# SBUF layout reordered onto 2 KiB boundaries with new overlays, and the opening of layer 0 rescheduled on PE and ScalarE

A Trainium2 kernel in raw Bass, reviewed for correctness before it was run.

## The reference

~~~python
import math
import jax, jax.numpy as jnp
from jax import lax
import numpy as np
D_MODEL = 1024
BATCH = 1
SEQ = 512
DEPTH = 2
CHUNK = 64
Q_BLOCK = 128
CONV_K = 4
EPS = 1e-6
GLA_HEADS = 4
GLA_DK = 64
GLA_DV = 128
GLA_QK = GLA_HEADS * GLA_DK
GLA_WIDTH = GLA_HEADS * GLA_DV
GLA_GATE_RANK = 16
GLA_GATE_TEMP = 16.0
DIFF_HEADS = 4
DIFF_DH = 64
DIFF_DV = 2 * DIFF_DH
DIFF_QK = DIFF_HEADS * 2 * DIFF_DH
DIFF_WIDTH = DIFF_HEADS * DIFF_DV
MIX_WIDTH = GLA_WIDTH + DIFF_WIDTH
GLA_CONV_WIDTH = 2 * GLA_QK + GLA_WIDTH
SPLIT_SIZES = (GLA_QK, GLA_QK, GLA_WIDTH, GLA_GATE_RANK, GLA_WIDTH,
               DIFF_QK, DIFF_QK, DIFF_WIDTH, DIFF_WIDTH)
IN_WIDTH = 2 * GLA_QK + 2 * GLA_WIDTH + GLA_GATE_RANK + 2 * DIFF_QK + 2 * DIFF_WIDTH
def rms_norm(x, g):
    xf = x.astype(jnp.float32)
    y = xf * lax.rsqrt(jnp.mean(xf * xf, axis=-1, keepdims=True) + EPS)
    return (y * g.astype(jnp.float32)).astype(x.dtype)
def split_columns(p):
    idx = np.cumsum(np.array(SPLIT_SIZES))[:-1].tolist()
    return jnp.split(p, idx, axis=-1)
def causal_depthwise_conv(u, w):
    S = u.shape[1]
    up = jnp.pad(u, ((0, 0), (CONV_K - 1, 0), (0, 0)))
    out = up[:, 0:S] * w[0]
    for j in range(1, CONV_K):
        out = out + up[:, j:j + S] * w[j]
    return out
def gla_branch(q, k, v, glr, z, w_gk, b_gk, g_out):
    B, S, _ = q.shape
    nc = S // CHUNK
    f32 = jnp.float32
    q = q.astype(f32).reshape(B, nc, CHUNK, GLA_HEADS, GLA_DK) * (GLA_DK ** -0.5)
    k = k.astype(f32).reshape(B, nc, CHUNK, GLA_HEADS, GLA_DK)
    v = v.astype(f32).reshape(B, nc, CHUNK, GLA_HEADS, GLA_DV)
    log_a = jax.nn.log_sigmoid((glr @ w_gk + b_gk).astype(f32)) / GLA_GATE_TEMP
    log_a = log_a.reshape(B, nc, CHUNK, GLA_HEADS, GLA_DK)
    b = jnp.cumsum(log_a, axis=2)
    b_end = b[:, :, -1]
    k_dec = k * jnp.exp(b_end[:, :, None] - b)
    u = jnp.einsum('bnchk,bnchv->nbhkv', k_dec, v)
    a = jnp.exp(b_end).transpose(1, 0, 2, 3)
    def step(state, inp):
        a_c, u_c = inp
        state = a_c[..., None] * state + u_c
        return state, state
    s0 = jnp.zeros((B, GLA_HEADS, GLA_DK, GLA_DV), f32)
    _, states = lax.scan(step, s0, (a, u))
    o = jnp.einsum('bnchk,nbhkv->bnchv', q, states)
    o = rms_norm(o, g_out).reshape(B, S, GLA_WIDTH)
    return o * jax.nn.silu(z.astype(f32))
def diff_branch(q, k, v, z, qn_g, kn_g, lam, lam_init, g_out):
    B, S, _ = q.shape
    f32 = jnp.float32
    q = rms_norm(q.reshape(B, S, DIFF_HEADS, 2, DIFF_DH), qn_g) * (DIFF_DH ** -0.5)
    k = rms_norm(k.reshape(B, S, DIFF_HEADS, 2, DIFF_DH), kn_g)
    v = v.astype(f32).reshape(B, S, DIFF_HEADS, DIFF_DV)
    key_chunk = jnp.arange(S) // CHUNK
    nb = S // Q_BLOCK
    qb = q.reshape(B, nb, Q_BLOCK, DIFF_HEADS, 2, DIFF_DH).transpose(1, 0, 2, 3, 4, 5)
    q_chunk = key_chunk.reshape(nb, Q_BLOCK)
    def block(args):
        qi, qc = args
        s = jnp.einsum('bqhmd,bkhmd->bhmqk', qi, k).astype(f32)
        mask = key_chunk[None, :] <= qc[:, None]
        s = jnp.where(mask, s, -jnp.inf)
        p = jax.nn.softmax(s, axis=-1)
        attn = p[:, :, 0] - lam * p[:, :, 1]
        return jnp.einsum('bhqk,bkhe->bqhe', attn, v)
    o = lax.map(block, (qb, q_chunk))
    o = o.transpose(1, 0, 2, 3, 4).reshape(B, S, DIFF_HEADS, DIFF_DV)
    o = rms_norm(o, g_out) * (1.0 - lam_init)
    return o.reshape(B, S, DIFF_WIDTH) * jax.nn.silu(z.astype(f32))
def first_inputs(seed: int = 0) -> dict:
    key = jax.random.key(seed)
    ks = jax.random.split(key, 18)
    f32 = jnp.float32
    L, D = DEPTH, D_MODEL
    n = lambda k, s, sc: (jax.random.normal(k, s, f32) * sc)
    return {
        "x": n(ks[0], (BATCH, SEQ, D), 1.0),
        "c": n(ks[1], (BATCH, D), 1.0),
        "w_ada": n(ks[2], (L, D, 3 * D), 0.5 * D ** -0.5),
        "b_ada": n(ks[3], (L, 3 * D), 0.02),
        "norm_g": 1.0 + n(ks[4], (L, D), 0.02),
        "w_in": n(ks[5], (L, D, IN_WIDTH), D ** -0.5),
        "conv_w": n(ks[6], (L, CONV_K, GLA_CONV_WIDTH), CONV_K ** -0.5),
        "w_gk": n(ks[7], (L, GLA_GATE_RANK, GLA_QK), GLA_GATE_RANK ** -0.5),
        "b_gk": n(ks[8], (L, GLA_QK), 0.1),
        "gla_norm_g": 1.0 + n(ks[9], (L, GLA_DV), 0.02),
        "qn_g": 1.0 + n(ks[10], (L, DIFF_DH), 0.02),
        "kn_g": 1.0 + n(ks[11], (L, DIFF_DH), 0.02),
        "lam_q1": n(ks[12], (L, DIFF_DH), 0.1),
        "lam_k1": n(ks[13], (L, DIFF_DH), 0.1),
        "lam_q2": n(ks[14], (L, DIFF_DH), 0.1),
        "lam_k2": n(ks[15], (L, DIFF_DH), 0.1),
        "diff_norm_g": 1.0 + n(ks[16], (L, DIFF_DV), 0.02),
        "w_out": n(ks[17], (L, MIX_WIDTH, D), MIX_WIDTH ** -0.5),
    }
def first_block(x, c, w_ada, b_ada, norm_g, w_in, conv_w, w_gk, b_gk, gla_norm_g,
              qn_g, kn_g, lam_q1, lam_k1, lam_q2, lam_k2, diff_norm_g, w_out):
    f32 = jnp.float32
    c_act = jax.nn.silu(c)
    for l in range(DEPTH):
        mod = c_act @ w_ada[l] + b_ada[l]
        shift, scale, gate = jnp.split(mod, 3, axis=-1)
        h = rms_norm(x, norm_g[l]) * (1.0 + scale[:, None]) + shift[:, None]
        proj = h @ w_in[l]
        gq, gk, gv, glr, gz, dq, dk, dv, dz = split_columns(proj)
        gqkv = jax.nn.silu(causal_depthwise_conv(jnp.concatenate([gq, gk, gv], axis=-1), conv_w[l]))
        gq, gk, gv = jnp.split(gqkv, [GLA_QK, 2 * GLA_QK], axis=-1)
        o_gla = gla_branch(gq, gk, gv, glr, gz, w_gk[l], b_gk[l], gla_norm_g[l])
        lam_init = 0.8 - 0.6 * math.exp(-0.3 * l)
        lam = (jnp.exp(jnp.sum(lam_q1[l].astype(f32) * lam_k1[l].astype(f32)))
               - jnp.exp(jnp.sum(lam_q2[l].astype(f32) * lam_k2[l].astype(f32))) + lam_init)
        o_diff = diff_branch(dq, dk, dv, dz, qn_g[l], kn_g[l], lam, lam_init, diff_norm_g[l])
        y = jnp.concatenate([o_gla, o_diff], axis=-1).astype(x.dtype) @ w_out[l]
        x = x + gate[:, None] * y
    return x
DEPTH_2 = 1
CHUNK_2 = 128
A_WIDTH = D_MODEL
A_HEADS = 8
A_HEAD_DIM = A_WIDTH // A_HEADS
B_WIDTH = D_MODEL
B_GROUPS = 16
B_GROUP_DIM = B_WIDTH // B_GROUPS
CONV_WIDTH = 3
D_FF = ((8 * D_MODEL // 3 + 127) // 128) * 128
N_IN = 2 * A_WIDTH + 3 * B_WIDTH + 2 * D_MODEL
def rmsnorm(x, g):
    x32 = x.astype(jnp.float32)
    y = x32 * lax.rsqrt(jnp.mean(x32 * x32, axis=-1, keepdims=True) + EPS)
    return y.astype(x.dtype) * g
def swiglu(h, w_in, w_out):
    gate, up = jnp.split(h @ w_in, 2, axis=-1)
    return (jax.nn.silu(gate) * up) @ w_out
def spatial_gating(u, v, norm_g, w_s, b_s):
    bsz, s, _ = v.shape
    v = rmsnorm(v, norm_g)
    v = v.reshape(bsz, s // CHUNK_2, CHUNK_2, A_HEADS, A_HEAD_DIM)
    v = jnp.einsum('hqp,bcphd->bcqhd', w_s, v) + b_s.T[None, None, :, :, None]
    return u * v.reshape(bsz, s, A_WIDTH)
def short_conv(t, w):
    s = t.shape[1]
    pad = CONV_WIDTH // 2
    tp = jnp.pad(t, ((0, 0), (pad, CONV_WIDTH - 1 - pad), (0, 0)))
    out = w[0] * tp[:, 0:s]
    for k in range(1, CONV_WIDTH):
        out = out + w[k] * tp[:, k:k + s]
    return out
def hybrid_mixer(h, w_in, sgu_norm, sgu_w, sgu_b, conv_w, w_proj_a, w_proj_b, w_out):
    z = h @ w_in
    za, zb, zg = jnp.split(z, [2 * A_WIDTH, 2 * A_WIDTH + 3 * B_WIDTH], axis=-1)
    u, v = jnp.split(jax.nn.gelu(za), 2, axis=-1)
    y_a = spatial_gating(u, v, sgu_norm, sgu_w, sgu_b) @ w_proj_a
    gate_b, gate_c, xb = jnp.split(zb, 3, axis=-1)
    y_b = (gate_b * short_conv(gate_c * xb, conv_w)) @ w_proj_b
    g_a, g_b = jnp.split(zg, 2, axis=-1)
    merged = jax.nn.sigmoid(g_a) * y_a + jax.nn.sigmoid(g_b) * y_b
    return merged @ w_out
def second_inputs(seed: int = 0) -> dict:
    key = jax.random.key(seed)
    ks = jax.random.split(key, 20)
    f32 = jnp.float32
    def nrm(k, shape, scale):
        return jax.random.normal(k, shape, f32) * scale
    def gain(k, shape):
        return 1.0 + 0.05 * jax.random.normal(k, shape, f32)
    return {
        "x": nrm(ks[0], (BATCH, SEQ, D_MODEL), 1.0),
        "ffn1_norm": gain(ks[1], (DEPTH_2, D_MODEL)),
        "ffn1_w_in": nrm(ks[2], (DEPTH_2, D_MODEL, 2 * D_FF), D_MODEL ** -0.5),
        "ffn1_w_out": nrm(ks[3], (DEPTH_2, D_FF, D_MODEL), D_FF ** -0.5),
        "mix_norm": gain(ks[4], (DEPTH_2, D_MODEL)),
        "w_in": nrm(ks[5], (DEPTH_2, D_MODEL, N_IN), D_MODEL ** -0.5),
        "sgu_norm": gain(ks[6], (DEPTH_2, A_WIDTH)),
        "sgu_w": nrm(ks[7], (DEPTH_2, A_HEADS, CHUNK_2, CHUNK_2), CHUNK_2 ** -0.5),
        "sgu_b": gain(ks[8], (DEPTH_2, A_HEADS, CHUNK_2)),
        "conv_w": nrm(ks[9], (DEPTH_2, CONV_WIDTH, B_WIDTH), CONV_WIDTH ** -0.5),
        "w_proj_a": nrm(ks[10], (DEPTH_2, A_WIDTH, D_MODEL), A_WIDTH ** -0.5),
        "w_proj_b": nrm(ks[11], (DEPTH_2, B_WIDTH, D_MODEL), B_WIDTH ** -0.5),
        "w_out": nrm(ks[12], (DEPTH_2, D_MODEL, D_MODEL), D_MODEL ** -0.5),
        "ffn2_norm": gain(ks[13], (DEPTH_2, D_MODEL)),
        "ffn2_w_in": nrm(ks[14], (DEPTH_2, D_MODEL, 2 * D_FF), D_MODEL ** -0.5),
        "ffn2_w_out": nrm(ks[15], (DEPTH_2, D_FF, D_MODEL), D_FF ** -0.5),
        "final_norm": gain(ks[16], (D_MODEL,)),
    }
def second_block(x, ffn1_norm, ffn1_w_in, ffn1_w_out, mix_norm, w_in, sgu_norm, sgu_w,
              sgu_b, conv_w, w_proj_a, w_proj_b, w_out, ffn2_norm, ffn2_w_in,
              ffn2_w_out, final_norm):
    for l in range(DEPTH_2):
        x = x + 0.5 * swiglu(rmsnorm(x, ffn1_norm[l]), ffn1_w_in[l], ffn1_w_out[l])
        x = x + hybrid_mixer(rmsnorm(x, mix_norm[l]), w_in[l], sgu_norm[l], sgu_w[l],
                             sgu_b[l], conv_w[l], w_proj_a[l], w_proj_b[l], w_out[l])
        x = x + 0.5 * swiglu(rmsnorm(x, ffn2_norm[l]), ffn2_w_in[l], ffn2_w_out[l])
    return rmsnorm(x, final_norm)
def setup_inputs(seed=0):
    out = dict(first_inputs(seed))
    for name, value in second_inputs(seed + 1).items():
        if name != "x":
            out[name + "_2"] = value
    return out
def reference(
    x, c, w_ada, b_ada, norm_g, w_in, conv_w, w_gk, b_gk, gla_norm_g, qn_g, kn_g, lam_q1,
    lam_k1, lam_q2, lam_k2, diff_norm_g, w_out, ffn1_norm_2, ffn1_w_in_2, ffn1_w_out_2,
    mix_norm_2, w_in_2, sgu_norm_2, sgu_w_2, sgu_b_2, conv_w_2, w_proj_a_2, w_proj_b_2, w_out_2,
    ffn2_norm_2, ffn2_w_in_2, ffn2_w_out_2, final_norm_2,
):
    x = first_block(
        x, c, w_ada, b_ada, norm_g, w_in, conv_w, w_gk, b_gk, gla_norm_g, qn_g, kn_g, lam_q1,
        lam_k1, lam_q2, lam_k2, diff_norm_g, w_out,
    )
    return second_block(
        x, ffn1_norm_2, ffn1_w_in_2, ffn1_w_out_2, mix_norm_2, w_in_2, sgu_norm_2, sgu_w_2,
        sgu_b_2, conv_w_2, w_proj_a_2, w_proj_b_2, w_out_2, ffn2_norm_2, ffn2_w_in_2,
        ffn2_w_out_2, final_norm_2,
    )
_drawn_inputs = setup_inputs
def setup_inputs(seed=0):
    import zlib
    import numpy as np
    out = dict(_drawn_inputs(seed))
    spreads = {}
    factors = {'norm_g': 7.128,
     'w_gk': 3.165,
     'b_gk': 8.0,
     'gla_norm_g': 8.0,
     'qn_g': 8.0,
     'kn_g': 8.0,
     'lam_q1': 5.909,
     'lam_k1': 4.574,
     'lam_q2': 4.798,
     'lam_k2': 6.183,
     'diff_norm_g': 8.0,
     'sgu_norm_2': 200.0,
     'sgu_b_2': 200.0,
     'ffn2_norm_2': 83.912,
     'ffn1_norm_2': 8.0,
     'ffn1_w_in_2': 2.867,
     'ffn1_w_out_2': 2.875,
     'mix_norm_2': 5.925}
    for name, (base, spread) in spreads.items():
        noise = np.random.default_rng([zlib.crc32(name.encode()), seed]).standard_normal(out[name].shape)
        drawn = base * np.exp(spread * noise) if base else spread * noise
        out[name] = __import__('jax').numpy.asarray(drawn.astype(out[name].dtype))
    for name, factor in factors.items():
        out[name] = (out[name] * factor).astype(out[name].dtype)
    return out
~~~

## The kernel before

This version passed the check below.

Parts that the change does not touch are left out, as marked.

~~~python
import math
from contextlib import ExitStack
import numpy as np
import concourse.bass as bass
import concourse.mybir as mybir
F32 = mybir.dt.float32
F32R = mybir.dt.float32r
ALU = mybir.AluOpType
ACT = mybir.ActivationFunctionType
AX_X = mybir.AxisListType.X
P = 128
D = 1024
S = 512
KT = D // P
TB = S // P
EPS = 1e-6
LAYERS = 2
CHUNK = 64
NCH = S // CHUNK
HEADS = 4
DK = 64
RANK = 16
CONV_K = 4
GLA_QK = 256
WIDTH = 512
D_FF = 2816
FT = D_FF // P
FH = FT // 2
CW = 16 * P
FW = FH * P
NEG = -1.0e30
L_CONV, L_Q, L_K, L_V, L_Z, L_OUT = 4, 2, 2, 2, 4, 4
L_UNITS = L_Q + L_K + L_V + L_CONV + L_Z + L_OUT
M_V, M_U, M_CX, M_GB, M_MERGE, M_OUT = 4, 4, 8, 4, 16, 4
M_UNITS = M_V + M_U + M_CX + M_GB + M_MERGE + M_OUT
FFN_UNITS = FT + KT
FFN_CHUNKS = FT + 2 * KT
UNIT0 = {"layer0": 0, "layer1": L_UNITS, "ffn1": 2 * L_UNITS}
UNIT0["mixer"] = UNIT0["ffn1"] + FFN_UNITS
UNIT0["ffn2"] = UNIT0["mixer"] + M_UNITS
CHUNK0 = {"layer0": 0, "layer1": L_UNITS, "ffn1": 2 * L_UNITS}
CHUNK0["mixer"] = CHUNK0["ffn1"] + FFN_CHUNKS
CHUNK0["ffn2"] = CHUNK0["mixer"] + M_UNITS
STEPS = HEADS * TB
ALIGN = 128
LATE_SETS = (((0, 2 * D, 2 * D + D), (1, 0, D)), ((1, D, 2 * D),))
LATE_COLS = (2 * D, D)
ADA_LATE = len(LATE_SETS) * KT
LATE_BUFS = 3
ADA_COLS = 4
def layer_order():
    parts = [("part", stage, j, p) for stage, n in
             (("conv", L_CONV), ("k", L_K), ("q", L_Q), ("v", L_V), ("z", L_Z))
             for j in range(n) for p in range(4)]
    after = {}
    def put(n, *stage):
        after.setdefault(n, []).append(stage)
    put(1, "gate_rows")
    put(2, "gate_turn")
    put(3, "lr")
    put(6, "gate")
    put(10, "decay")
    for m in range(KT):
        put(2 * m + 2, "conv", m)
    put(14, "conv_act", range(0, 4))
    put(19, "conv_act", range(4, KT))
    put(21, "k_sums", 0)
    put(21, "turn_k")
    for tb in range(TB):
        put(21 + tb, "turn_v", tb)
    put(25, "k_sums", 1)
    for tb in range(TB):
        put(25 + 2 * tb, "outer", tb)
    put(26, "k_norm")
    for tb in range(TB):
# ... lines 76 to 115 left out
ORDER = layer_order()
PART0 = {"conv": 0, "k": L_CONV, "q": L_CONV + L_K, "v": L_CONV + L_K + L_Q,
         "z": L_CONV + L_Q + L_K + L_V}
def emptied(unit, t):
    return 2 * (unit // 2) + 3 + t
def step(s):
    qb, h = TB - 1 - s // HEADS, s % HEADS
    return qb, h, P * (qb + 1)
def mix_bank(j):
    return 2 + j if j < TB else j
def lam_init(l):
    return 0.8 - 0.6 * math.exp(-0.3 * l)
def build(nc, ins, out):
    ctx = ExitStack()
    with ctx:
        def sem(name):
            return ctx.enter_context(nc.semaphore(name))
        base = nc.sbuf_base
        top = nc.sbuf_usable_end
        base = (base + 63) // 64 * 64
        cursor = [base]
        def at(name, shape, dt, offset):
            n = 4 * int(np.prod(shape[1:]))
            assert offset + n <= top, (name, offset + n, top)
            return nc.alloc_sbuf_tensor_at(name, shape, dt, offset=offset, align_bytes=4)
        def sb(name, shape, dt=F32):
            n = (4 * int(np.prod(shape[1:])) + 31) // 32 * 32
            t = at(name, shape, dt, cursor[0])
            cursor[0] += n
            return t
        ps = ctx.enter_context(nc.psum_tensor("ps", [P, 8, 512], F32))
        x = sb("x", [P, KT, S])
        xh = sb("xh", [P, KT, S], F32R)
        xl = sb("xl", [P, KT, S], F32R)
        raw = [sb(f"raw{u}", [P, CW]) for u in range(2)]
        wh = [sb(f"wh{u}", [P, CW], F32R) for u in range(2)]
        wl = [sb(f"wl{u}", [P, CW], F32R) for u in range(2)]
        ones = sb("ones", [P, P])
        ident = sb("ident", [P, P])
        later = sb("later", [P, P])
        inchunk = sb("inchunk", [P, 2])
        inhalf = sb("inhalf", [P, 32])
        eps = sb("eps", [P, 3])
        ada_sums = sb("ada_sums", [P, 2, 4])
        spare = sb("spare", [P, 2])
        sumsq = sb("sumsq", [P, S])
        sq = sb("sq", [P, 2, S])
        tmp = sb("tmp", [P, 2, S])
        diag = sq[:, 1].rearrange("p (b c) -> p b c", b=TB)
        norm_sd = sb("norm_sd", [P, TB])
        norm_r = sb("norm_r", [P, TB])
        mod = sb("mod", [P, LAYERS, 24])
        b_ada = sb("b_ada", [P, LAYERS, 24])
        norm_g = sb("norm_g", [P, LAYERS, KT])
        gains = sb("gains", [P, 4, KT])
        c_col = sb("c_col", [P, KT])
        c_act = sb("c_act", [P, KT])
        conv_w = sb("conv_w", [P, LAYERS, KT, CONV_K])
        conv2_w = sb("conv2_w", [P, KT, 3])
        sgu_g = sb("sgu_g", [P, KT])
        qk_g = sb("qk_g", [P, LAYERS, 2])
        qkg = sb("qkg", [P, LAYERS])
        lam_in = sb("lam_in", [P, LAYERS, 4, DK])
        lam_p = sb("lam_p", [P, LAYERS, 2, DK])
        lam_s = sb("lam_s", [P, LAYERS, 2])
        lam_e = sb("lam_e", [P, LAYERS, 2])
        neglam = sb("neglam", [P, LAYERS])
        o_g = sb("o_g", [P, LAYERS, 2])
        o_rows = sb("o_rows", [2 * LAYERS, P])
        c_wide = sb("c_wide", [P, KT, 32])
        wgk = sb("wgk", [2 * RANK + 1, LAYERS, GLA_QK])
        glr = sb("glr", [2 * RANK + 1, S])
        wr_raw = sb("wr_raw", [P, LAYERS, KT, RANK])
        cursor[0] = (cursor[0] + ALIGN - 1) // ALIGN * ALIGN
        arena = cursor[0]
        def place(name, shape, dt=F32):
            n = (4 * int(np.prod(shape[1:])) + 31) // 32 * 32
            t = at(name, shape, dt, cursor[0])
            cursor[0] += n
            return t
        ada_w = [place(f"ada_w{b}", [P, KT, 2, S]) for b in range(2)]
        xn = place("xn", [P, KT, S])
        cursor[0] = arena
        u_in = place("u_in", [P, KT, S + CONV_K - 1])
        cursor[0] = (cursor[0] + ALIGN - 1) // ALIGN * ALIGN
        at_conv = cursor[0]
        conv = place("conv", [P, KT, S])
        q = place("q", [P, HEADS, S])
        k_tok = place("k_tok", [P, TB, WIDTH])
        at_kf = cursor[0]
        kf = place("kf", [P, HEADS, S])
        at_v = cursor[0]
        v = place("v", [P, TB, WIDTH])
        at_zg = cursor[0]
        zg = place("zg", [P, TB, 2 * WIDTH])
        at_p = cursor[0]
        prob = place("prob", [P, 2, S])
        attn_t = place("attn_t", [P, 2, S])
        k_sq = place("k_sq", [P, TB, 256])
        at_od = cursor[0]
        o_diff = place("o_diff", [P, TB, WIDTH])
        ss_k = place("ss_k", [P, TB, 8])
        r_qk = place("r_qk", [P, 2, TB, 8])
        nrq = place("nrq", [P, TB, 8])
        smax = place("smax", [P, 2, 2])
        nbias = place("nbias", [P, 2, 2])
        zs = place("zs", [P, 2, 2])
        rz = place("rz", [P, TB, 2])
        share = place("share", [P, 2, 1])
        ss_o = place("ss_o", [P, 2, TB, HEADS])
        sd_o = place("sd_o", [P, 2, TB, HEADS])
        r_o = place("r_o", [P, 2, TB, HEADS])
        aend = place("aend", [P, 2, NCH])
        states = at("states", [P, NCH, 2, 256], F32, arena)
        log_a = at("log_a", [P, TB, 256], F32, at_kf)
        decay = at("decay", [P, TB, 256], F32, at_kf + 4096)
        gv = at("gv", [P, TB, WIDTH], F32, at_p)
        soft = k_sq
        wr = at("wr", [P, KT, P], F32R, at_p)
        o_gla = at("o_gla", [P, TB, WIDTH], F32, at_conv + 4 * S * 4)
        o = (o_gla, o_diff)
        ada_late = [at(f"ada_late{n}", [P, 2 * D], F32, (at_zg, at_zg + 8 * D, at_v)[n]) for n in range(LATE_BUFS)]
        gate_w = [at(f"gate_w{j}", [P, 2, D], F32, (at_zg, at_zg + 8 * D, at_v, at_kf)[j]) for j in range(4)]
        mix_h = [at(f"mix_h{g}", [P, HEADS, S], F32R, (arena, at_conv + KT * S * 4)[g]) for g in range(2)]
        mix_l = [at(f"mix_l{g}", [P, HEADS, S], F32R, (arena + HEADS * S * 4, at_conv + 12 * S * 4)[g]) for g in range(2)]
        cursor[0] = arena
        fh = place("fh", [P, FT, S], F32R)
        fl = place("fl", [P, FT, S], F32R)
        gate = place("gate", [P, 2, S])
        r_bc = place("r_bc", [P, S])
        cursor[0] = arena
        at_v2 = cursor[0]
        v2 = place("v2", [P, TB, D])
        u2 = place("u2", [P, KT, S])
        mh = at("mh", [P, KT, S], F32R, at_v2)
        bl = at("bl", [P, KT, S], F32R, at_v2 + KT * S * 4)
        ah = place("ah", [P, KT, S], F32R)
        al = place("al", [P, KT, S], F32R)
        at_m = cursor[0]
        cv = place("cv", [P, KT, S])
        bh = at("bh", [P, KT, S], F32R, at_m)
        at_ml = cursor[0]
        ml = place("ml", [P, KT, S], F32R)
        ws_t = at("ws_t", [P, KT, P], F32, at_ml)
        bs = at("bs", [P, KT, P], F32, at_ml + 4096)
        v2_sq = at("v2_sq", [P, D], F32, at_ml + 8192)
        ss_v = at("ss_v", [P, 3, TB], F32, at_ml + 12288)
        gc = place("gc", [P, 2, S])
        tpad = place("tpad", [P, 2, S + 2])
        y = at("y", [P, KT, S], F32, arena)
        raw_landed = [sem(f"raw_landed{u}") for u in range(2)]
        w_high = sem("w_high")
        w_ready = sem("w_ready")
        half_split = sem("half_split")
        half_used = sem("half_used")
        tile_done = sem("tile_done")
        banks_free = [sem(f"banks_free{u}") for u in range(2)]
        small_in = sem("small_in")
        x_in = sem("x_in")
        c_in = sem("c_in")
        mod_in = sem("mod_in")
        mod_ready = sem("mod_ready")
        xn_ready = sem("xn_ready")
        ada_landed = [sem(f"ada_landed{k}") for k in range(KT)]
        late_landed = [sem(f"late_landed{n}") for n in range(LATE_BUFS)]
        late_used = sem("late_used")
        consts = sem("consts")
        dve_step = sem("dve_step")
        act_step = sem("act_step")
        pool_step = sem("pool_step")
        c_ready = sem("c_ready")
        late_rows = sem("late_rows")
        late_cols = sem("late_cols")
        late_mod = sem("late_mod")
        gate_landed = [sem(f"gate_landed{j}") for j in range(4)]
        gate_rows = sem("gate_rows")
        gate_copied = sem("gate_copied")
        gate_cols = sem("gate_cols")
        gate_mod = sem("gate_mod")
# ... lines 295 to 382 left out
        for l in range(LAYERS):
            segments += [(ins[f"layer{l}_stream"], L_UNITS, CW)]
        segments += [(ins["ffn1_in_stream"], FT, CW), (ins["ffn1_out_stream"], 2 * KT, FW),
                     (ins["mixer_stream"], M_UNITS, CW),
                     (ins["ffn2_in_stream"], FT, CW), (ins["ffn2_out_stream"], 2 * KT, FW)]
        CHUNKS = sum(count for _, count, _ in segments)
        small = [
# ... lines 390 to 393 left out
        N_SMALL = 16 * (len(small) + 4 + LAYERS)
        @block.sync
        def _(sp):
            sp.dma_start(c_col[:], ins["c_col"]).then_inc(c_in, 16)
            sp.dma_start(x[:], ins["x_t"]).then_inc(x_in, 16)
            sp.dma_start(raw[0][:], ins["layer0_stream"][0]).then_inc(raw_landed[0], 16)
            for b in range(2):
                for j in range(TB):
                    for a in range(2):
                        sp.dma_start(ada_w[b][:, 2 * j:2 * j + 2, a],
                                     ins["w_ada"][0, 2 * j:2 * j + 2, :, a * D + b * S:a * D + b * S + S]
                                     .rearrange("k p c -> p k c")).then_inc(ada_landed[b * TB + j], 16)
            sp.dma_start(raw[1][:], ins["layer0_stream"][1]).then_inc(raw_landed[1], 16)
            def load_pair(dram, size, i, chunk):
                for u in range(2):
                    sp.wait_ge(half_split, i * 2 + (chunk + u - 1))
                    sp.wait_ge(w_ready, i * 2 + (chunk + u - 1))
                    sp.dma_start(raw[u][:, 0:size], dram[i * 2 + u]).then_inc(raw_landed[u], 16)
            chunk = 2
            for n, (dram, count, size) in enumerate(segments):
                if n < LAYERS:
                    runs = ((0 if n else 2, L_CONV), (L_CONV + L_Q, L_CONV + L_Q + L_K), (L_CONV, L_CONV + L_Q),
                            (L_CONV + L_Q + L_K, L_UNITS))
                else:
                    runs = ((0, count),)
                for c0, c1 in runs:
# ... lines 420 to 427 left out
        def _(pool):
# ... lines 429 to 438 left out
            def split(size, i, chunk, u):
                pool.wait_ge(w_high, i * 2 + (chunk + u + 1))
                for half in range(2):
                    cols = slice(half * size // 2, (half + 1) * size // 2)
                    last = nc.gpsimd.tensor_tensor(wl[u][:, cols], raw[u][:, cols], wh[u][:, cols].bitcast(F32),
                                                   ALU.subtract)
                    last.then_inc(half_split if half == 0 else w_ready, 1)
            chunk = 0
            for _, count, size in segments:
# ... lines 448 to 451 left out
        N_CONST = 10
        @block.scalar
        def _(act):
# ... lines 455 to 471 left out
            def link(ins_):
                chain[0] += 1
                ins_.then_inc(act_step, 1)
                act.wait_ge(act_step, chain[0])
            def take_high(chunk, i=0):
                if isinstance(i, int) and chunk >= CHUNKS:
                    return
                u = chunk % 2
                act.wait_ge(raw_landed[u], i * 16 + (16 * (chunk // 2) + 16))
                nc.scalar.activation(wh[u][:], raw[u][:], ACT.Copy).then_inc(w_high, 1)
            act.wait_ge(c_in, 16)
            nc.scalar.activation(c_act[:], c_col[:], ACT.Silu).then_inc(c_ready, 1)
# ... lines 484 to 495 left out
            def squares(n, ms=range(KT)):
                for m in ms:
                    at_ = n * KT + m
                    if n == 0:
                        act.wait_ge(x_in, 16)
                    else:
                        act.wait_ge(x_ready, at_ - KT + 1)
                    if at_ >= 2:
                        act.wait_ge(sq_used, at_ - 1)
                    nc.scalar.activation(sq[:, m % 2], x[:, m], ACT.Square).then_inc(sq_ready, 1)
            def raw_high(n, gain, m):
                act.wait_ge(x_ready, (n - 1) * KT + m + 1)
                nc.scalar.activation(xh[:, m], x[:, m], ACT.Copy, scale=gain[:, m:m + 1]
                                     ).then_inc(high_ready, 1)
            def output_squares(n, unit, chunk, count, gain=None):
                def both(m):
                    if gain is not None:
                        raw_high(n, gain, m)
                    squares(n, (m,))
                for j in range(count):
                    both(2 * j)
                    if j == count - 1:
                        nc.scalar.activation(spare[:, 0:1], eps[:, 0:1], ACT.Sqrt)
                        both(2 * j + 1)
                    act.wait_ge(tile_done, 2 * (unit + j + 1))
                    if j < count - 1:
                        take_high(chunk + j + 2)
                        both(2 * j + 1)
            def norm(n, splits=True):
                first = (0, CHUNK0["layer1"], CHUNK0["ffn1"], CHUNK0["mixer"], CHUNK0["ffn2"], CHUNKS)[n]
                if not splits:
                    take_high(first + 1)
                act.wait_ge(norm_ss, n + 1)
                nc.scalar.activation(norm_sd[:], ps[:, 6, 0:TB], ACT.Sqrt, bias=eps[:, 0:1],
                                     scale=1.0 / D).then_inc(norm_root, 1)
                if n == 0:
                    small_loads(0)
                    for b in range(2):
                        act.wait_ge(ada_rows, b + 1)
                        nc.scalar.activation(attn_t[:, b], ps[:, 4 + b], ACT.Copy).then_inc(rows_copied, 1)
                        if b:
                            take_high(first + 1)
                        act.wait_ge(mod_ready, b + 1)
                        for k in range(4 * b, 4 * b + 4):
                            act.wait_ge(xn_ready, k + 1)
                            nc.scalar.activation(xh[:, k], xn[:, k], ACT.Identity, bias=mod[:, 0, k:k + 1],
                                                 scale=mod[:, 0, 8 + k:9 + k]).then_inc(high_ready, 1)
                        if b == 0:
                            small_loads(1)
                    act.wait_ge(lam_ready, 1)
                    nc.scalar.activation(lam_e[:], lam_s[:], ACT.Exp).then_inc(lam_exp, 1)
                    return
                if splits:
                    take_high(first + 1)
                    for k in range(KT):
                        high(f"norm{n}", k, xh[:, k])
            def high(name, k, dst):
                at_ = SPLIT0[name] + k
                act.wait_ge(tmp_ready, at_ + 1)
                nc.scalar.activation(dst, tmp[:, k % 2], ACT.Copy).then_inc(high_ready, 1)
            act.wait_ge(consts, N_CONST)
            mod_loads()
            squares(0)
            take_high(0)
            for l in range(LAYERS):
                unit0 = UNIT0[f"layer{l}"]
                norm(l)
                def empty(stage, j, t):
                    unit = unit0 + PART0[stage] + j
                    u = unit % 2
                    act.wait_ge(tile_done, 2 * unit + t + 1)
                    last = (stage, j) == ("z", L_Z - 1)
                    if t and not last:
                        take_high(unit + 2)
                    bank = ps[:, t]
                    func = ACT.Silu if last else ACT.Copy
                    if stage == "conv":
                        dst = u_in[:, 2 * j + t, CONV_K - 1:]
                    elif stage == "q":
                        dst = q[:, 2 * j + t]
                    else:
                        dst = {"k": k_tok, "v": v, "z": zg}[stage][:, 2 * t:2 * t + 2, 256 * j:256 * j + 256]
                        bank = bank.rearrange("p (b c) -> p b c", b=2)
                    nc.scalar.activation(dst, bank, func).then_inc(banks_free[u], 1)
                    if t and last:
                        take_high(unit + 2)
                def mix_highs(j):
                    g, tb = j // TB, j % TB
                    act.wait_ge(o_turned, l * 8 + j + 1)
                    nc.scalar.activation(mix_h[g][:, :, tb * P:tb * P + P],
                                         ps[:, mix_bank(j)].rearrange("p (h c) -> p h c", h=4),
                                         ACT.Copy, scale=o_g[:, l, g:g + 1]).then_inc(mix_high, 1)
# ... lines 588 to 610 left out
                for stage, *at_ in ORDER:
# ... lines 612 to 668 left out
                    elif stage == "q_norm":
                        act.wait_ge(q_ss, l + 1)
                        nc.scalar.activation(r_qk[:, 1].rearrange("p b (h m) -> p b h m", m=2),
                                             ps[:, 4].rearrange("p (b h r) -> p b h r", b=TB, h=HEADS)[:, :, :, 0:2],
                                             ACT.Sqrt, bias=eps[:, 0:1], scale=1.0 / DK).then_inc(q_root, 1)
                        act.wait_ge(o_var, 2 * l + 1)
                        nc.scalar.activation(sd_o[:, 0], ss_o[:, 0], ACT.Sqrt, bias=eps[:, 1:2],
                                             scale=1.0 / P).then_inc(o_root, 1)
                    elif stage == "turn_keys":
                        for h in at_[0]:
                            act.wait_ge(k_turned, l * HEADS + h + 1)
                            nc.scalar.activation(kf[:, h], ps[:, 2 + h % 2], ACT.Copy).then_inc(kf_ready, 1)
                    elif stage == "attn":
# ... lines 682 to 713 left out
            def ffn(name, n, late, next_gain=None):
# ... lines 715 to 737 left out
                for m in range(KT):
                    act.wait_ge(half_used, (0 if name == "ffn1" else KT) + m + 1)
                    take_high(chunk + 2 * m + 2)
                    if m < KT - 1:
# ... lines 742 to 823 left out
        def _(pe):
            def products(bank_ap, wt, xk, first, last):
                (w0, w1), (x0, x1) = wt, xk
                nc.tensor.matmul(bank_ap, w0, x0, start=first, stop=False)
# ... lines 828 to 831 left out
            def half_ready(i, chunk, u, half):
                pe.wait_ge(w_ready if half else half_split, i * 2 + (chunk + u + 1))
            def chunk_ready(i, chunk, u):
                for half in range(2):
# ... lines 836 to 847 left out
            def token_block(u, tb, bank):
                cols = slice(tb * P, tb * P + P)
                dst = ps[:, bank + tb // 2, (tb % 2) * 256:(tb % 2) * 256 + 256]
                for k in range(KT):
                    w = slice(k * 256, k * 256 + 256)
                    nc.tensor.matmul(dst, xh[:, k, cols], wh[u][:, w], start=(k == 0), stop=False)
                    nc.tensor.matmul(dst, xl[:, k, cols], wh[u][:, w], start=False, stop=False)
                    last = nc.tensor.matmul(dst, xh[:, k, cols], wl[u][:, w], start=False,
                                            stop=(k == KT - 1))
                return last
            def token_unit(i, unit, chunk, u):
                claim(i, unit, u)
                chunk_ready(i, chunk, u)
                for tb in range(TB):
                    last = token_block(u, tb, 2 * u)
                    if tb % 2:
                        last.then_inc(tile_done, 1)
            def first_steps(moving, low0, ks):
                for k in ks:
                    pe.wait_ge(low_ready, low0 + k + 1)
                    for t in range(2):
                        cols = slice((t * KT + k) * P, (t * KT + k + 1) * P)
                        last = products(ps[:, t], (wh[0][:, cols], wl[0][:, cols]),
                                        (moving[0][:, k], moving[1][:, k]), k == 0, k == KT - 1)
                        if k == KT - 1:
                            last.then_inc(tile_done, 1)
            def first_feature_unit(unit, chunk, moving, low0, sums_of=None):
                claim(0, unit, 0)
                chunk_ready(0, chunk, 0)
                first_steps(moving, low0, range(KT // 2))
                if sums_of is not None:
                    norm_sums(sums_of)
                first_steps(moving, low0, range(KT // 2, KT))
            def first_token_unit(unit, chunk, u, low0=None, sums_of=None):
                claim(0, unit - u, u)
                chunk_ready(0, chunk - u, u)
                for k in range(KT):
# ... lines 885 to 889 left out
                    for tb in range(TB):
                        cols = slice(tb * P, tb * P + P)
                        dst = ps[:, 2 * u + tb // 2, (tb % 2) * 256:(tb % 2) * 256 + 256]
                        nc.tensor.matmul(dst, xh[:, k, cols], wh[u][:, w],
                                         start=(k == 0 and tb % 2 == 0), stop=False)
                        nc.tensor.matmul(dst, xl[:, k, cols], wh[u][:, w], start=False, stop=False)
                        last = nc.tensor.matmul(dst, xh[:, k, cols], wl[u][:, w], start=False,
                                                stop=(k == KT - 1 and tb % 2 == 1))
                        if low0 is not None and k == KT - 1 and tb % 2:
# ... lines 899 to 904 left out
            def units(count, unit, chunk, body):
                with pe.Fori(0, count // 2) as i:
                    for u in range(2):
                        body(i, unit, chunk, u)
            both_x = [(xh, xl), (xh, xl)]
            def ada_tile(b, j):
                pe.wait_ge(ada_landed[b * TB + j], 32)
                for kk in range(2):
# ... lines 913 to 949 left out
                    nc.tensor.matmul(ps[:, 6, tb:tb + 1], sumsq[:, tb * P:tb * P + P], ones[:, 0:1],
                                     start=(tb == 0), stop=False)
                gate_tiles(between)
                pe.wait_ge(sq_ready, (n + 1) * KT)
                for tb in range(TB):
                    last = nc.tensor.matmul(ps[:, 6, tb:tb + 1], sq[:, 1, tb * P:tb * P + P], ones[:, 0:1],
                                            start=False, stop=(tb == TB - 1))
                last.then_inc(norm_ss, 1)
            def norm_spread(n):
                pe.wait_ge(diag_ready, n + 1)
                nc.tensor.matmul(ps[:, 7], ones[:], sq[:, 1], start=True,
                                 stop=True).then_inc(norm_bc, 1)
            def norm(n):
                norm_sums(n)
                norm_spread(n)
            pe.wait_ge(consts, N_CONST)
            for l in range(LAYERS):
                unit0 = UNIT0[f"layer{l}"]
                if l == 0:
                    first = (xh, xl), SPLIT0["norm0"]
                    norm_sums(0)
                    pe.wait_ge(c_ready, 2)
                    ada_tile(0, 0)
                    ada_tile(0, 1)
                    norm_spread(0)
                    ada_tile(0, 2)
                    ada_tile(0, 3)
                    ada_turn(0)
                    claim(0, unit0, 0)
                    chunk_ready(0, unit0, 0)
                    for j in range(TB):
                        first_steps(*first, range(j, j + 1))
                        ada_tile(1, j)
                    ada_turn(1)
                    first_steps(*first, range(TB, KT))
                else:
                    norm_sums(1, range(0, 2))
                    gate_tiles(range(2, 5))
                    norm_spread(1)
                    gate_tiles(range(5, KT))
                def part(stage, j, p):
                    unit = unit0 + PART0[stage] + j
                    u, t, half = unit % 2, p // 2, p % 2
                    if (stage, j) == ("conv", 0):
                        if p == 0 and l:
                            first_feature_unit(unit0, unit0, (xh, xl), SPLIT0[f"norm{l}"])
                        return
                    if half == 0:
                        pe.wait_ge(banks_free[(unit - 1) % 2], emptied(unit - 1, t))
                    if stage in ("conv", "q"):
                        if half == 0:
                            half_ready(0, unit, 0, t)
                        for k in range(half * KT // 2, (half + 1) * KT // 2):
                            cols = slice((t * KT + k) * P, (t * KT + k + 1) * P)
                            last = products(ps[:, t], (wh[u][:, cols], wl[u][:, cols]),
                                            (xh[:, k], xl[:, k]), k == 0, k == KT - 1)
                    else:
                        if p == 0:
                            chunk_ready(0, unit, 0)
                        last = token_block(u, p, 0)
                    if half:
                        last.then_inc(tile_done, 1)
                out_unit = unit0 + L_UNITS - L_OUT
                def turn_output(j):
                    g, tb = j // TB, j % TB
                    pe.wait_ge(o_normed, l * 8 + j + 1)
                    for h in range(HEADS):
                        last = nc.tensor.transpose(ps[:, mix_bank(j), h * P:h * P + P],
                                                   o[g][:, tb, h * P:h * P + P], ident[:])
                    last.then_inc(o_turned, 1)
                def first_out(u, t, ks):
                    for k in ks:
                        cols = slice((t * KT + k) * P, (t * KT + k + 1) * P)
                        g, h = k // HEADS, k % HEADS
                        last = products(ps[:, 2 * u + t], (wh[u][:, cols], wl[u][:, cols]),
                                        (mix_h[g][:, h], mix_l[g][:, h]), k == 0, k == KT - 1)
                    if ks[-1] == KT - 1:
                        last.then_inc(tile_done, 1)
# ... lines 1028 to 1059 left out
                def outer(tb):
                    if tb:
                        pe.wait_ge(state_ready, l * NCH + 2 * tb)
                    for p in range(2):
                        for half in range(2):
# ... lines 1065 to 1071 left out
                def read_out(tb):
                    pe.wait_ge(state_ready, l * NCH + 2 * tb + 2)
                    if tb:
                        pe.wait_ge(gla_copied, l * TB + tb)
                    for half in range(2):
                        c = 2 * tb + half
                        for h in range(HEADS):
                            rows = slice(64 * (h % 2), 64 * (h % 2) + 64)
                            last = nc.tensor.matmul(
                                ps[64 * half:64 * half + 64, 6 + h % 2, (h // 2) * P:(h // 2) * P + P],
                                conv[rows, h // 2, c * CHUNK:(c + 1) * CHUNK],
                                states[rows, c, h // 2, (h % 2) * P:(h % 2) * P + P],
                                start=True, stop=True)
                    last.then_inc(gla_o, 1)
                for stage, *at_ in ORDER:
# ... lines 1087 to 1107 left out
                    elif stage == "lr":
                        pe.wait_ge(lr_w, l + 1)
                        for k in range(KT):
                            nc.tensor.matmul(ps[:, 4], wr[:, k], xh[:, k], start=(k == 0), stop=False)
                            last = nc.tensor.matmul(ps[:, 4], wr[:, k], xl[:, k], start=False, stop=(k == KT - 1))
                        last.then_inc(glr_done, 1)
# ... lines 1114 to 1165 left out
                    elif stage == "q_sums":
                        pe.wait_ge(q_sq, (l + 1) * HEADS)
                        pe.wait_ge(state_ready, (l + 1) * NCH)
                        for h in range(HEADS):
                            last = nc.tensor.matmul(ps[32 * h:32 * h + 32, 5], inhalf[:], (sq, tmp)[h // 2][:, h % 2],
# ... lines 1171 to 1177 left out
                    elif stage == "turn_keys":
# ... lines 1179 to 1182 left out
                        for h in at_[0]:
                            if h >= 2:
                                pe.wait_ge(kf_ready, l * HEADS + h - 1)
                            for tb in range(TB):
                                last = nc.tensor.transpose(ps[:, 2 + h % 2, tb * P:tb * P + P],
                                                           k_tok[:, tb, h * P:h * P + P], ident[:])
                            last.then_inc(k_turned, 1)
                    elif stage == "attn":
                        s = at_[0]
                        if s == 0:
                            pe.wait_ge(kf_ready, (l + 1) * HEADS)
                            pe.wait_ge(q_scaled, (l + 1) * 2)
                            pe.wait_ge(q_root, l + 1)
# ... lines 1196 to 1313 left out
        def _(dve):
# ... lines 1315 to 1379 left out
            def residual(n, unit, scale_of, whole_unit, late=False, gain=None):
                for m in range(KT):
                    j, t = (m, 0) if whole_unit else (m // 2, m % 2)
                    u = j % 2
                    if m:
                        add_square(n, m - 1)
                        if gain is not None:
                            raw_low(n, gain, m - 1)
                    dve.wait_ge(tile_done, 2 * (unit + j) + (2 if whole_unit else t + 1))
                    y_in = ps[:, 2 * u + t]
                    if late:
# ... lines 1391 to 1479 left out
            for l in range(LAYERS):
# ... lines 1481 to 1533 left out
                for stage, *at_ in ORDER:
# ... lines 1535 to 1580 left out
                    elif stage == "outer":
                        for c in (2 * at_[0], 2 * at_[0] + 1):
                            dve.wait_ge(outer_done, l * NCH + 2 * at_[0] + 2)
                            if c:
                                dve.wait_ge(state_ready, l * NCH + c)
                            for p in range(2):
                                if c == 0:
# ... lines 1588 to 1600 left out
                    elif stage == "q_squares":
                        for h in at_[0]:
                            copied("q", h // 2, h % 2)
                            nc.vector.tensor_tensor((sq, tmp)[h // 2][:, h % 2], q[:, h], q[:, h], ALU.mult
                                                    ).then_inc(q_sq, 1)
                        dve.wait_ge(q_sq, l * HEADS + at_[0][1] + 1)
                        half = q[:, at_[0][0]:at_[0][1] + 1]
                        nc.vector.tensor_scalar(half, half, qkg[:, l:l + 1], None, ALU.mult).then_inc(q_scaled, 1)
# ... lines 1609 to 1636 left out
                    elif stage == "diff_ss":
                        qb = at_[0]
                        dve.wait_ge(o_copied, l * STEPS + HEADS * (TB - qb))
                        head_sums(1, qb)
                        if qb == 0:
# ... lines 1642 to 1659 left out
            def ffn(name, n, gain, late=False, next_gain=None):
                if late:
                    raw_done(f"norm{n}")
                    dve.wait_ge(r_copied, 1 if name == "ffn1" else 2)
                else:
                    norm(n, gain)
# ... lines 1666 to 1696 left out
            unit = UNIT0["mixer"]
            nc.vector.memset(tpad[:], 0.0).then_inc(dve_step, 1)
            chain[0] += 1
            dve.wait_ge(dve_step, chain[0])
# ... lines 1701 to 1780 left out
def kernel(x, c, w_ada, b_ada, norm_g, w_in, conv_w, w_gk, b_gk, gla_norm_g, qn_g, kn_g, lam_q1, lam_k1,
# ... lines 1782 to 1826 left out
    ins = {name: nc.dram_tensor(name, a.shape, F32, kind="ExternalInput").ap() for name, a in arrays.items()}
    out = nc.dram_tensor("y_t", (P, KT, S), F32, kind="ExternalOutput").ap()
# ... lines 1829 to 1832 left out
~~~

## The change

The small constants move to the front of SBUF and the large tensors start on a 2048-byte boundary, so that the 2 KiB rows of x, its high and low parts, the weight buffers and the arena are aligned. `u_in`, whose rows are not 2 KiB long, moves behind the aligned layer buffers together with `states` and the first mixing halves. `tpad` and `v2_sq` move into mixer memory that is idle at their time, to win back the space. In layer 0 the second half of the adaptive-modulation product runs earlier on PE, and the high split of chunk 1 comes after the second group of xh writes.

~~~diff
--- before.py
+++ after.py
@@ -41,9 +41,9 @@
 CHUNK0 = {"layer0": 0, "layer1": L_UNITS, "ffn1": 2 * L_UNITS}
 CHUNK0["mixer"] = CHUNK0["ffn1"] + FFN_CHUNKS
 CHUNK0["ffn2"] = CHUNK0["mixer"] + M_UNITS
 STEPS = HEADS * TB
-ALIGN = 128
+ALIGN = 2048
 LATE_SETS = (((0, 2 * D, 2 * D + D), (1, 0, D)), ((1, D, 2 * D),))
 LATE_COLS = (2 * D, D)
 ADA_LATE = len(LATE_SETS) * KT
 LATE_BUFS = 3
@@ -143,14 +143,8 @@
             t = at(name, shape, dt, cursor[0])
             cursor[0] += n
             return t
         ps = ctx.enter_context(nc.psum_tensor("ps", [P, 8, 512], F32))
-        x = sb("x", [P, KT, S])
-        xh = sb("xh", [P, KT, S], F32R)
-        xl = sb("xl", [P, KT, S], F32R)
-        raw = [sb(f"raw{u}", [P, CW]) for u in range(2)]
-        wh = [sb(f"wh{u}", [P, CW], F32R) for u in range(2)]
-        wl = [sb(f"wl{u}", [P, CW], F32R) for u in range(2)]
         ones = sb("ones", [P, P])
         ident = sb("ident", [P, P])
         later = sb("later", [P, P])
         inchunk = sb("inchunk", [P, 2])
@@ -186,8 +180,14 @@
         wgk = sb("wgk", [2 * RANK + 1, LAYERS, GLA_QK])
         glr = sb("glr", [2 * RANK + 1, S])
         wr_raw = sb("wr_raw", [P, LAYERS, KT, RANK])
         cursor[0] = (cursor[0] + ALIGN - 1) // ALIGN * ALIGN
+        x = sb("x", [P, KT, S])
+        xh = sb("xh", [P, KT, S], F32R)
+        xl = sb("xl", [P, KT, S], F32R)
+        raw = [sb(f"raw{u}", [P, CW]) for u in range(2)]
+        wh = [sb(f"wh{u}", [P, CW], F32R) for u in range(2)]
+        wl = [sb(f"wl{u}", [P, CW], F32R) for u in range(2)]
         arena = cursor[0]
         def place(name, shape, dt=F32):
             n = (4 * int(np.prod(shape[1:])) + 31) // 32 * 32
             t = at(name, shape, dt, cursor[0])
@@ -195,10 +195,8 @@
             return t
         ada_w = [place(f"ada_w{b}", [P, KT, 2, S]) for b in range(2)]
         xn = place("xn", [P, KT, S])
         cursor[0] = arena
-        u_in = place("u_in", [P, KT, S + CONV_K - 1])
-        cursor[0] = (cursor[0] + ALIGN - 1) // ALIGN * ALIGN
         at_conv = cursor[0]
         conv = place("conv", [P, KT, S])
         q = place("q", [P, HEADS, S])
         k_tok = place("k_tok", [P, TB, WIDTH])
@@ -213,8 +211,10 @@
         attn_t = place("attn_t", [P, 2, S])
         k_sq = place("k_sq", [P, TB, 256])
         at_od = cursor[0]
         o_diff = place("o_diff", [P, TB, WIDTH])
+        at_u = cursor[0]
+        u_in = place("u_in", [P, KT, S + CONV_K - 1])
         ss_k = place("ss_k", [P, TB, 8])
         r_qk = place("r_qk", [P, 2, TB, 8])
         nrq = place("nrq", [P, TB, 8])
         smax = place("smax", [P, 2, 2])
@@ -225,9 +225,9 @@
         ss_o = place("ss_o", [P, 2, TB, HEADS])
         sd_o = place("sd_o", [P, 2, TB, HEADS])
         r_o = place("r_o", [P, 2, TB, HEADS])
         aend = place("aend", [P, 2, NCH])
-        states = at("states", [P, NCH, 2, 256], F32, arena)
+        states = at("states", [P, NCH, 2, 256], F32, at_u)
         log_a = at("log_a", [P, TB, 256], F32, at_kf)
         decay = at("decay", [P, TB, 256], F32, at_kf + 4096)
         gv = at("gv", [P, TB, WIDTH], F32, at_p)
         soft = k_sq
@@ -235,10 +235,10 @@
         o_gla = at("o_gla", [P, TB, WIDTH], F32, at_conv + 4 * S * 4)
         o = (o_gla, o_diff)
         ada_late = [at(f"ada_late{n}", [P, 2 * D], F32, (at_zg, at_zg + 8 * D, at_v)[n]) for n in range(LATE_BUFS)]
         gate_w = [at(f"gate_w{j}", [P, 2, D], F32, (at_zg, at_zg + 8 * D, at_v, at_kf)[j]) for j in range(4)]
-        mix_h = [at(f"mix_h{g}", [P, HEADS, S], F32R, (arena, at_conv + KT * S * 4)[g]) for g in range(2)]
-        mix_l = [at(f"mix_l{g}", [P, HEADS, S], F32R, (arena + HEADS * S * 4, at_conv + 12 * S * 4)[g]) for g in range(2)]
+        mix_h = [at(f"mix_h{g}", [P, HEADS, S], F32R, (at_u, at_conv + KT * S * 4)[g]) for g in range(2)]
+        mix_l = [at(f"mix_l{g}", [P, HEADS, S], F32R, (at_u + HEADS * S * 4, at_conv + 12 * S * 4)[g]) for g in range(2)]
         cursor[0] = arena
         fh = place("fh", [P, FT, S], F32R)
         fl = place("fl", [P, FT, S], F32R)
         gate = place("gate", [P, 2, S])
@@ -257,12 +257,12 @@
         at_ml = cursor[0]
         ml = place("ml", [P, KT, S], F32R)
         ws_t = at("ws_t", [P, KT, P], F32, at_ml)
         bs = at("bs", [P, KT, P], F32, at_ml + 4096)
-        v2_sq = at("v2_sq", [P, D], F32, at_ml + 8192)
-        ss_v = at("ss_v", [P, 3, TB], F32, at_ml + 12288)
+        v2_sq = at("v2_sq", [P, D], F32, at_m)
+        ss_v = at("ss_v", [P, 3, TB], F32, at_ml + 12544)
         gc = place("gc", [P, 2, S])
-        tpad = place("tpad", [P, 2, S + 2])
+        tpad = at("tpad", [P, 2, S + 2], F32, at_ml + 8192)
         y = at("y", [P, KT, S], F32, arena)
         raw_landed = [sem(f"raw_landed{u}") for u in range(2)]
         w_high = sem("w_high")
         w_ready = sem("w_ready")
@@ -532,17 +532,17 @@
                     small_loads(0)
                     for b in range(2):
                         act.wait_ge(ada_rows, b + 1)
                         nc.scalar.activation(attn_t[:, b], ps[:, 4 + b], ACT.Copy).then_inc(rows_copied, 1)
-                        if b:
-                            take_high(first + 1)
                         act.wait_ge(mod_ready, b + 1)
                         for k in range(4 * b, 4 * b + 4):
                             act.wait_ge(xn_ready, k + 1)
                             nc.scalar.activation(xh[:, k], xn[:, k], ACT.Identity, bias=mod[:, 0, k:k + 1],
                                                  scale=mod[:, 0, 8 + k:9 + k]).then_inc(high_ready, 1)
                         if b == 0:
                             small_loads(1)
+                        else:
+                            take_high(first + 1)
                     act.wait_ge(lam_ready, 1)
                     nc.scalar.activation(lam_e[:], lam_s[:], ACT.Exp).then_inc(lam_exp, 1)
                     return
                 if splits:
@@ -976,13 +976,16 @@
                     ada_tile(0, 3)
                     ada_turn(0)
                     claim(0, unit0, 0)
                     chunk_ready(0, unit0, 0)
-                    for j in range(TB):
-                        first_steps(*first, range(j, j + 1))
+                    first_steps(*first, range(0, 1))
+                    ada_tile(1, 0)
+                    first_steps(*first, range(1, 2))
+                    for j in range(1, TB):
                         ada_tile(1, j)
+                    first_steps(*first, range(2, 3))
                     ada_turn(1)
-                    first_steps(*first, range(TB, KT))
+                    first_steps(*first, range(3, KT))
                 else:
                     norm_sums(1, range(0, 2))
                     gate_tiles(range(2, 5))
                     norm_spread(1)
~~~

## The check

The check is the build for the chip, then a run in the instruction-level simulator with its race detector on. The run must end, and the outputs must be finite and agree with the reference within bounds. The ways it can end:

A. it passes
B. a data race: two accesses to the same memory (SBUF, PSUM or DRAM) that nothing orders, a PSUM bank conflict among them
C. a semaphore race: a wait that different increments can meet, or an increment or clear that is not ordered with a wait and can change what the wait sees
D. deadlock or hang: instructions wait on each other for ever, whether the build finds the cycle, the simulator stops, or the run times out
E. NaN or inf turns up in an output or on the way
F. wrong values: finite, but they differ from the reference by more than the check allows
G. a read of memory that was never written or still holds another tile's data, or an access out of bounds
H. the build refuses the kernel: no space, an operand or instruction that the hardware rules do not allow, or a check of the builder such as low-precision accumulation
I. the chip stops the program with an error

## The review, before the run

**Space.** The small tensors add up to 23040 bytes. With any base up to 1504 they round up to 24576. Adding 48 KiB for x, xh and xl and 48 KiB for raw, wh and wl puts the arena at 122880. The layer layout needs 103616, the mixer 102400 and the FFN 96256, so the end is 226496. The old version ended at base + 227872 and built, so this one fits.

**Overlays inside the layer.** `at_conv` is now the arena start. Relative offsets are conv 0, q 16384, k_tok 24576, kf 32768, v 40960, zg 49152, `at_p` 65536, attn_t 69632, k_sq 73728, o_diff 77824 and u_in 86016. `states`, `mix_h[0]` and `mix_l[0]` follow `at_u`, so they keep their old relation to u_in. `o_gla`, `mix_h[1]` and `mix_l[1]` keep their relation to conv.

**Overlays against the ada buffers.** ada_w0 is 0–32768, ada_w1 is 32768–65536 and xn is 65536–81920. In the old layout `at_p` was 82048, just past xn, so prob, attn_t, wr and k_sq did not touch it. Now `at_p` equals the start of xn. attn_t occupies 69632–73728, so `attn_t[:, 0]` is exactly `xn[:, 2]` and `attn_t[:, 1]` is exactly `xn[:, 3]`.

Both are live together in `norm(0)`. ScalarE runs `nc.scalar.activation(attn_t[:, b], ps[:, 4 + b], ACT.Copy)` directly after `act.wait_ge(ada_rows, b + 1)`. It reads `xn[:, k]` afterwards, under `xn_ready`.

The writer of xn must be VectorE, from the spread in PSUM bank 7. PE issues `norm_spread(0)` before `ada_tile(0, 2)`, so xn can be filled while the ada weights still arrive. Nothing visible orders that write of `xn[:, 2]` against the copy of row set 0. If xn comes first, the copy destroys it before it becomes xh. If the copy comes first, xn can destroy the rows before `ada_turn(0)` reads them.

If the hidden VectorE code writes xn only after `mod_ready`, the second half is still open. VectorE presumably reads `xn[:, 3]` again to form the low part. The copy into `attn_t[:, 1]` follows `ada_tile(1, 3)`. The old PE order put that tile after `first_steps` for k = 3, hence after `low_ready` 4. The new order puts it after k = 1, which proves only `low_ready` 2.

`wr`, now on xn[0] and xn[1], is a weaker case. It is probably rounded after those rows are consumed.

**Late ada loads.** zg now lies on ada_w1 instead of mainly on xn, and v lies wholly on ada_w1. Waits that covered xn for k ≥ 4 imply that `ada_turn(1)` finished, so ada_w1 is drained.

**Mixer overlays.** tpad is at 90112–94224, over the FFN `gate` and 16 bytes of r_bc. Its memset follows ffn1 in VectorE's program, after the residual's `tile_done` waits. ss_v starts at `at_ml + 12544`, beyond tpad's end at 12304. v2_sq on cv[0:2] should be finished before the gated convolution starts. ml is written in the merge stage, after tpad's use.

**FFN over layer 1.** gate and r_bc now cover mix_h[0] and mix_l[0]. Both are written after the last output `tile_done`, directly or through the norm chain.

**Deadlock.** `first_steps` for k = 0 to 3 needs only the b = 0 modulation. `ada_turn(1)` needs `rows_copied` 2, which needs `ada_tile(1, 3)` and the first four highs. There is no cycle. `take_high(1)` moves, but its count does not, and PE needs chunk 1 only after chunk 0.

**PSUM and numerics.** Banks and accumulation order within each group are unchanged.

The least trusted place is attn_t over xn during `norm(0)`. The race detector should stop there before any comparison. Should some hidden wait order the accesses, wrong values are the next likeliest failure.

A 6%, B 79%, C 1%, D 2%, E 2%, F 7%, G 1%, H 1%, I 1%.

Forecast: B.

## The result

The version read memory that it had not written, or went out of bounds.

~~~text
RuntimeError: Attempt to read data for sbuf tensor xn_95 (id: 52) accessed memory that's potentially conflicting with
  - attn_t_103 (line 140, 
~~~

## The repair

A later version passed the same check. Against the failing version:

~~~diff
--- before.py
+++ after.py
@@ -526,19 +526,19 @@
                 if not splits:
                     take_high(first + 1)
                 act.wait_ge(norm_ss, n + 1)
                 nc.scalar.activation(norm_sd[:], ps[:, 6, 0:TB], ACT.Sqrt, bias=eps[:, 0:1],
                                      scale=1.0 / D).then_inc(norm_root, 1)
                 if n == 0:
                     small_loads(0)
                     for b in range(2):
                         act.wait_ge(ada_rows, b + 1)
-                        nc.scalar.activation(attn_t[:, b], ps[:, 4 + b], ACT.Copy).then_inc(rows_copied, 1)
+                        nc.scalar.activation(gate[:, b], ps[:, 4 + b], ACT.Copy).then_inc(rows_copied, 1)
                         act.wait_ge(mod_ready, b + 1)
                         for k in range(4 * b, 4 * b + 4):
                             act.wait_ge(xn_ready, k + 1)
                             nc.scalar.activation(xh[:, k], xn[:, k], ACT.Identity, bias=mod[:, 0, k:k + 1],
                                                  scale=mod[:, 0, 8 + k:9 + k]).then_inc(high_ready, 1)
                         if b == 0:
                             small_loads(1)
                         else:
                             take_high(first + 1)
@@ -913,19 +913,19 @@
                     for a in range(2):
                         g = 2 * kk + a
                         last = nc.tensor.matmul(ps[32 * g:32 * g + 32, 4 + b], c_wide[:, 2 * j + kk],
                                                 ada_w[b][:, 2 * j + kk, a], start=(j == 0), stop=(j == TB - 1))
                 if j == TB - 1:
                     last.then_inc(ada_rows, 1)
             def ada_turn(b):
                 pe.wait_ge(rows_copied, b + 1)
                 for i in range(TB):
-                    last = nc.tensor.transpose(ps[:, 2 + b, i * P:i * P + P], attn_t[:, b, i * P:i * P + P], ident[:])
+                    last = nc.tensor.transpose(ps[:, 2 + b, i * P:i * P + P], gate[:, b, i * P:i * P + P], ident[:])
                 last.then_inc(ada_cols, 1)
             def late_tile(n):
                 k, buf, half = n % KT, n % LATE_BUFS, n // KT
                 loads = [len(LATE_SETS[i // KT]) for i in range(n + 1) if i % LATE_BUFS == buf]
                 pe.wait_ge(late_landed[buf], 16 * sum(loads))
                 if k == 0 and half:
                     pe.wait_ge(late_rows, half)
                 w = LATE_COLS[half] // ADA_COLS
                 for b in range(ADA_COLS):
~~~

## Which parts matter

Each of these was run through the same check:

- only the part of the repair at lines 535 to 535 (from `nc.scalar.activation(attn_t[:, b], ps[:, 4 + b], ACT.Copy).then_inc(ro`) of the failing version: failed with a data race ("RaceCondition: Single-core race (core 0) / READ(attn_t_103) without proper synchronization with prior op WRITE(xn_95) which is DVE instruction #22, but this READ is only synchronized with DVE instructions through #19. / Prior Instruction I-8294 : DVE TensorTensor out=[dt.float32@xn_95_set+1024:[[4096, 128], [1, 512]]] in=[dt.float32@x_84_set+1024:[[4096, 128], [1, 512]], dt.float32@ps_set+3584:[[4096, 128], [1, 512]]] op=AluOpType.mult  update:S[xn_ready]++1")
- only the part of the repair at lines 922 to 922 (from `last = nc.tensor.transpose(ps[:, 2 + b, i * P:i * P + P], attn_t[:, b,`) of the failing version: produced NaN or inf ("NonfiniteError: ps has 2048 nan elements, 100%")

## Why

**The fault.** `u_in` moved from the start of the arena to just behind `o_diff`, so the tensors from `conv` to `o_diff` slid down by 16512 bytes. That is 16480 bytes of `u_in` rounded up to the old 128-byte boundary.

Offsets from the arena start show what this did to `attn_t`.

- `ada_w` takes 0–65536 and `xn` takes 65536–81920, one row of 2048 bytes per k.
- Before the change `at_p` was 82048 and `attn_t` was 86144–90240, wholly past `xn`.
- After it `at_p` is 65536 and `attn_t` is 69632–73728. So `attn_t[:, 0]` is `xn[:, 2]` and `attn_t[:, 1]` is `xn[:, 3]`.

**The events.** In `norm(0)` ScalarE parks the modulation rows with `nc.scalar.activation(attn_t[:, b], ps[:, 4 + b], ACT.Copy)`. For b = 0 the waits printed in `norm` before it are `norm_ss` and `act.wait_ge(ada_rows, b + 1)`. It reads `xn[:, 0:4]` later, after `mod_ready` and `xn_ready`.

Nothing printed makes the writer of `xn` wait for that copy. The first partial run names the writer: a DVE TensorTensor with `out=[dt.float32@xn_95_set+1024`. Element 1024 is row 2 of 512, exactly `attn_t[:, 0]`. Its second input at `ps_set+3584` is bank 7, which `norm_spread(0)` fills before `ada_tile(0, 2)` in PE's program.

The row can therefore be normalised before the modulation rows are finished. The copy then puts those rows over it, and a later read through the name `xn` finds bytes last written as `attn_t`. That agrees with the message. A read of `xn[:, 2]` in the ScalarE loop with b = 0 fits best, but the cut message names neither instruction nor row.

**The repair.** Both ends of the parking place move together: the copy writes `gate[:, b]` and the transposes in `ada_turn` read `gate[:, b]`. `gate` lies at 90112–94208, past `ada_w` and `xn`.

It does lie inside the new `u_in` (86016–102496). The drains that fill `u_in` come later: the first conv drain waits for `tile_done`, which PE raises at k = 7 of `first_steps`, after `ada_turn(1)` in its program. The parked rows and `xn` now lie in separate bytes, so this is a cure and not a silencing of the check.

**The runs of parts.** Both lines are needed.

- Moving only the copy leaves PE transposing `attn_t`, now just `xn` under another name. The detector reports READ(attn_t_103) against WRITE(xn_95), with PE synchronised only through DVE instruction #19 and the write at #22.
- Moving only the transpose makes PE read a `gate` that nothing has filled, and NaN appears in `ps`.

**What had no part.** The repair leaves the new order of `first_steps` and `ada_tile`, the later `take_high(first + 1)`, the `tpad`, `v2_sq` and `ss_v` overlays, and `wr` over `xn[:, 0:2]` as they were. The version passes with them.

**Not settled.** The copy and the DVE write of `xn[:, 2]` also appear unordered in the failing version. The evidence does not tell why the conflicting read was reported before a race. The lines that write `xn` and zero the edge columns of `u_in` are left out.

## On a chip

Yes: a chip could compute with wrong numbers, because the copy can replace `xn[:, 2]` before it becomes `xh`, or a later write of `xn[:, 2]` can replace the modulation rows before PE transposes them. A write that happened to fall after those transposes would spare this row. `xn[:, 3]` becomes `xh` before the copy for b = 1 in ScalarE's program, so there the danger is to a later read of it, such as one for the low part. This rests on the offsets in the code, on the missing order shown by the first partial run, and on the Trainium skill's "Trainium Architecture — The Big Picture", which calls unsynchronised access to one memory by independent engines a real hazard. It was not run on a chip.

## The review in hindsight

The review found the cause to the byte: "`attn_t[:, 0]` is exactly `xn[:, 2]`". The decisive step was comparing the new offset of `at_p` with the end of `xn` and then asking which of the two is live in `norm(0)`. The first partial run bears out its reading in part: the write of `xn[:, 2]` is not ordered before the transposes that follow the copy.

It chose another letter, B at 79% with G at 1%. The step that went wrong is "The race detector should stop there before any comparison." It gave almost no weight to the check on reads of bytes that hold another tensor's data.

Its own sentence "If xn comes first, the copy destroys it before it becomes xh" describes a read through one name of bytes written through another, which is what G covers. The visible order favoured that branch: `norm_spread(0)` precedes `ada_tile(0, 2)`, while the copy waits for `ada_rows`. G deserved a share near that of B.

The extra argument about `low_ready` 2 and the moved tiles was not tested by itself: the repair removes the overlap that it depends on, and passes with the same PE order.

## What to carry to other kernels

When a large buffer moves within an overlaid arena, recompute the offset of every tensor placed after it, against every other layout of the same arena. Look first for a tensor borrowed as scratch outside its own phase, as `attn_t` was here during the opening norm. When the scratch moves, move its writer and its reader together: each half alone failed, one with a race and one with NaN. An overlay fault of this kind can surface as a conflicting read before any race is reported.
